# A change to a kernel

A Trainium2 kernel in raw Bass. Each change is traced through the code before it is run; then its result is given, and at the end why.

## The inputs

From the reference program:

~~~python
D_MODEL = 1024
BATCH = 1
SEQ = 512
DEPTH = 1
HEAD_DIM = 64
NSA_HEADS = 8
NSA_KV_HEADS = 2
SWA_HEADS = 8
SWA_KV_HEADS = 2
N_HEADS = NSA_HEADS + SWA_HEADS
MIX_WIDTH = N_HEADS * HEAD_DIM
CMP_LEN = 32
CMP_STRIDE = 16
CMP_HIDDEN = 128
SEL_LEN = 64
N_SEL = 16
NSA_WINDOW = 512
NSA_Q_BLOCK = 64
SWA_WINDOW = 128
SWA_Q_BLOCK = 128
D_FF = 2816
CONV_W = 3
PLE_DIM = 256
RMS_EPS = 1e-6
NEG_INF = -1e30
FORCE_BONUS = 1e6
NSA_Q_W = NSA_HEADS * HEAD_DIM
NSA_KV_W = NSA_KV_HEADS * HEAD_DIM
NSA_GATE_W = 3 * NSA_HEADS
SWA_Q_W = SWA_HEADS * HEAD_DIM
SWA_KV_W = SWA_KV_HEADS * HEAD_DIM
IN_SPLITS = [NSA_Q_W] + [NSA_KV_W] * 6 + [NSA_GATE_W, SWA_Q_W, SWA_KV_W, SWA_KV_W]
IN_WIDTH = sum(IN_SPLITS)
IN_SPLIT_POINTS = [int(v) for v in np.cumsum(IN_SPLITS)[:-1]]
DEPTH_2 = 2
CTX_LEN = 256
GRID_W = 64
N_MIXERS = 2
N_LAYERS_A = (DEPTH_2 + 1) // 2
N_LAYERS_B = DEPTH_2 // 2
BRANCH_WIDTH = D_MODEL
DA_HEAD_DIM = 64
DA_HEADS = BRANCH_WIDTH // (2 * DA_HEAD_DIM)
def setup_inputs(seed=0):
    out = dict(first_inputs(seed))
    for name, value in second_inputs(seed + 1).items():
        if name != "x":
            out[name + "_2"] = value
    return out
def setup_inputs(seed=0):
    import zlib
    import numpy as np
    out = dict(_drawn_inputs(seed))
    spreads = {}
    factors = {'cmp_pe_k': 8.0,
     'cmp_pe_v': 5.615,
     'attn_post_g': 3.562,
     'mlp_pre_g': 3.393,
     'conv_b': 8.0,
     'mlp_post_g': 5.152,
     'ada_b_2': 4.837,
     'pre_g_2': 3.731,
     'post_g_2': 4.706,
     'a_lambda_2': 3.996,
     'a_subln_g_2': 6.148,
     'b_qk_g_2': 8.0}
    for name, (base, spread) in spreads.items():
        noise = np.random.default_rng([zlib.crc32(name.encode()), seed]).standard_normal(out[name].shape)
        drawn = base * np.exp(spread * noise) if base else spread * noise
        out[name] = __import__('jax').numpy.asarray(drawn.astype(out[name].dtype))
    for name, factor in factors.items():
        out[name] = (out[name] * factor).astype(out[name].dtype)
    return out
~~~

## The kernel

This version passes the check below. Parts that the changes do not touch are left out, as marked.

~~~python
import math
import numpy as np
import concourse.bass as bass
from concourse import mybir
F32 = mybir.dt.float32
F32R = mybir.dt.float32r
I32 = mybir.dt.int32
ALU = mybir.AluOpType
ACT = mybir.ActivationFunctionType
AX = mybir.AxisListType
P = 128
S = 512
C = 256
D = 1024
KD = D // P
TX, TC = S // P, C // P
TA = TX + TC
T6 = TA * P
HD = 64
GD = 128
GROUPS, PER_G = 2, 4
NCMP, CMP_W = 31, 32
# ... lines 23 to 47 left out
    def up(self, event=None, by=1):
        self.n += by
        if event is not None:
            self.seen[event] = self.n
        return self.h, by
    def at(self, event):
        if self.known is None:
            return self.h, 1
        return self.h, self.known[self.name][event]
# ... lines 57 to 80 left out
class Memory:
    def __init__(self, nc, offset):
        self.nc, self.offset = nc, offset
    def tile(self, name, shape, dtype=F32):
        t = self.nc.alloc_sbuf_tensor_at(name, shape, dtype, offset=self.offset)
        self.offset += -(-4 * math.prod(shape[1:]) // 32) * 32
        return t
class Kernel:
    def __init__(self, nc, ins, outs, known):
        self.nc, self.ins, self.outs = nc, ins, outs
        self.sig = {n: Signal(nc, n, known) for n in SIGNALS}
# ... lines 92 to 103 left out
    def lay_memory(self):
        nc = self.nc
        self.ps = nc.alloc_psum_tensor("ps", [P, 8, 512], F32)
        m = Memory(nc, -(-nc.sbuf_base // 32) * 32)
        self.w_raw = m.tile("w_raw", [P, 2, 2, 512])
        self.w_hi, self.w_lo = m.tile("w_hi", [P, 2, KD, 512], F32R), m.tile("w_lo", [P, 2, KD, 512], F32R)
# ... lines 110 to 116 left out
        base = m.offset
# ... lines 118 to 121 left out
        after_h = m.offset
# ... lines 123 to 126 left out
        self.rows1 = Memory(nc, after_h).tile("rows1", [P, TX, D])
        self.y2 = Memory(nc, after_h + 4 * TX * D).tile("y2", [P, 2, D])
# ... lines 129 to 134 left out
        late = Memory(nc, at_k)
        self.x2, self.post1 = late.tile("x2", [P, TX, D]), late.tile("post1", [P, D])
# ... lines 137 to 158 left out
        late = Memory(nc, after_k)
        self.first_ff = late.tile("w_first_hi", [P, KD, 512], F32R), late.tile("w_first_lo", [P, KD, 512], F32R)
# ... lines 161 to 166 left out
        m = Memory(nc, after_h)
        self.h6 = m.tile("h6_hi", [P, KD, T6], F32R), m.tile("h6_lo", [P, KD, T6], F32R)
        after_h6 = m.offset
        self.prow, self.pcol = m.tile("p_rows", [P, TX, PE_IN]), m.tile("p_cols", [P, KP, S])
        self.wple, self.th = m.tile("w_ple", [P, KP, D]), m.tile("gate_tanh", [P, 2, 512])
# ... lines 172 to 178 stand in the diff
        assert m.offset <= after_h
        m = Memory(nc, base)
# ... lines 181 to 192 stand in the diff
        self.cosa, self.sina, self.lamt = m.tile("cos_a", [P, TX, HD // 2]), m.tile("sin_a", [P, TX, HD]), m.tile("lam", [P, 8])
# ... lines 194 to 200 stand in the diff
        self.gq, self.gk = tables.tile("gq", [P, GD]), tables.tile("gk", [P, GD])
        self.at8 = m.tile("p8_turned", [P, TA, 256])
        self.qcos, self.qsin = m.tile("q_cos", [P, TX, GD]), m.tile("q_sin", [P, TX, GD])
        self.v8 = m.tile("v8", [P, TA, 256])
        self.k8 = m.tile("k8_hi", [P, 2, T6], F32R), m.tile("k8_lo", [P, 2, T6], F32R)
        self.q8 = m.tile("q8_hi", [P, 2, 2, S], F32R), m.tile("q8_lo", [P, 2, 2, S], F32R)
# ... lines 207 to 214 left out
    def list_weights(self):
        ins, w = self.ins, []
# ... lines 217 to 238 left out
        for i in range(2):
            w.append((("q8", i), [(0, 512, b_in[:, i * 512:(i + 1) * 512])], 0, KD))
            c = D + 512 + i * 512
            w.append((("z8", i), [(0, 512, b_in[:, c:c + 512])], 0, KD))
# ... lines 243 to 254 stand in the diff
        return self.acc1[:, j, :, :] if (layer, j) < (0, EARLY_MOD) else self.acc
    def xin(self):
        return self.ins["x"].rearrange("(t p) d -> p t d", p=P)
    def ctx_in(self):
        return self.ins["ctx_2"].rearrange("(t p) d -> p t d", p=P)
    def row(self, v):
        return v.rearrange("(a n) -> a n", a=1).partition_broadcast(P)
# ... lines 262 to 266 left out
def sp_program(k, sp):
    s = k.sig
    for t in range(TX):
        sp.dma_start(k.rows1[:, t, :], k.xin()[:, t, :]).then_inc(*s[f"x_in{t}"].up("x", 16))
    pair = 0
    for tile, pieces, row0, chunks in k.weights:
        for q in range(0, chunks, 2):
# ... lines 274 to 276 left out
            for c0, n, src in pieces:
                rows = src[row0 + q * P:row0 + (q + 2) * P, :].rearrange("(c p) n -> p c n", p=P)
                sp.dma_start(k.w_raw[:, r, :, c0:c0 + n], rows).then_inc(*s[f"w_loaded{r}"].up(pair, 16))
            pair += 1
    sp.wait_ge(*s["prod"].at(("z8", 7)))
    sp.wait_ge(*s["gate_out"].at(2))
    sp.wait_ge(*s["x_out"].at(("7", TX - 1)))
    sp.dma_start(k.post9[:, :], k.row(k.gate_dram[2, :])).then_inc(*s["post9_in"].up("all", 16))
# ... lines 285 to 287 left out
def product_behind(tile):
    what = tile[0]
    if what == "kv":
        return ("kv", 0, 3) if tile[1] == 0 else ("v", TX - 1)
    if what in ("q", "ff"):
        return (*tile, 3)
    if what in ("o", "gate", "out1"):
        return (what, TX - 1, tile[1])
    if what == "out0":
        return (what, TA - 1, tile[1])
    if what == "down":
        return (*tile, TX - 1)
    if what == "head":
        return ("z", tile[1], 1)
    if what == "q8":
        return ("row8", 2 * tile[1] + 1, TX - 1)
    return ("kv8", TX + 1) if what == "kv8" else ("z8", 4 * tile[1] + 3)
# ... lines 305 to 314 left out
def pool_program(k, pool):
    s = k.sig
    pool.memset(k.ones[:, :], 1.0).then_inc(*s["ones_set"].up("ones"))
    for t in range(TX):
        if t % 2 == 0:
            pool.wait_ge(*s["rms"].at(("x1", t + 1)))
        pool.tensor_scalar(k.rows1[:, t, :], k.rows1[:, t, :], k.stat[:, 1, t:t + 1], None, ALU.mult).then_inc(*s["scaled"].up(("x1", t)))
    pair = 0
    for i, (tile, pieces, row0, chunks) in enumerate(k.weights):
        if i == 2:
# ... lines 325 to 342 stand in the diff
            if q == 0:
                s["w_split"].seen[tile] = s["w_split"].n
            pair += 1
# ... lines 346 to 352 left out
def pe_cols(k, pe, cols, tile, chunks, bank, c0, event, n=S):
# ... lines 354 to 357 left out
    m.then_inc(*k.sig["prod"].up(event))
def pe_rows(k, pe, cols, tile, chunks, t, bank, c0, n, event, out0=0, start=True, stop=True, k0=0):
    for c in range(chunks):
        if c % 2 == 0:
            pe.wait_ge(*split_at(k, tile, c))
        a = [x[:, k0 + c, t * P:(t + 1) * P] for x in cols]
        m = three(pe, k.ps[:, bank, out0:out0 + n], a, k.hl(tile, c, c0, n), start and c == 0, stop and c == chunks - 1)
    m.then_inc(*k.sig["prod"].up(event))
def pe_turn(k, pe, row, bank, g, event):
    for j in range(4):
        c = (4 * g + j) * P
        m = pe.transpose(k.ps[:, bank, j * P:(j + 1) * P], row[:, c:c + P], k.ident[:, :])
    m.then_inc(*k.sig["turn_ps"].up(event))
# ... lines 371 to 374 left out
class Quad:
# ... lines 376 to 386 left out
    def place(self, e):
        return self.slots[e // self.per_bank], (e % self.per_bank) * self.w
# ... lines 389 to 403 left out
HEAD_TILES = (0, 1, TX, TX + 1, 2, 3)
# ... lines 405 to 408 left out
def beside_units(hd):
    rows = [("row", hd + 1, t) for t in range(TA)] if hd < 7 else []
    return rows[0:TX] + [("z", hd, j) for j in range(2)] + rows[TX:]
def bank_order():
    units = [("row", 0, 3)]
# ... lines 414 to 430 left out
def beside8(n):
    pair, i = n // 8, n % 8
# ... lines 433 to 436 left out
    return ("out1", 0, i // 2 - 2), range(3 * (i % 2), 3 * (i % 2) + 3)
def done_beside8(n):
    if n == 0 or n > 28:
        return None
# ... lines 441 to 457 stand in the diff
OUT1_BANK = (5, 0, 2, 5)
def pe_program(k, pe):
    pe_block_one_attention(k, pe)
# ... lines 461 to 468 left out
def pe_block_one_attention(k, pe):
    s = k.sig
    pe.wait_ge(*s["consts"].at("all"))
    for t in range(TX):
        pe.wait_ge(*s["scaled"].at(("x1", t)))
        for g in range(2):
            if t >= 2:
                pe.wait_ge(*s["turn_lo"].at(("h1", t - 2, g)))
            pe_turn(k, pe, k.rows1[:, t, :], 4 + 2 * (t % 2) + g, g, ("h1", t, g))
    pe.wait_ge(*s["turn_lo"].at(("h1", TX - 1, 1)))
    for c in range(KD):
        if c % 2 == 0:
            pe.wait_ge(*split_at(k, ("kv", 0), c))
        for j in range(4):
            m = three(pe, k.ps[:, j, :], k.hl(("kv", 0), c, j * P, P), [x[:, c, :] for x in k.h1], c == 0, c == KD - 1)
            if c == KD - 1:
                m.then_inc(*s["prod"].up(("kv", 0, j)))
# ... lines 486 to 494 left out
    m.then_inc(*s["prod"].up("gcol"))
# ... lines 496 to 559 left out
    for e, c0 in q.heads(slot):
# ... lines 561 to 564 left out
def pe_quad_turn(k, pe, qs, q, i):
# ... lines 566 to 573 left out
    for e in range(PER_G):
# ... lines 575 to 577 left out
        else:
            slot, c0 = q.place(e)
# ... lines 580 to 603 left out
    for slot in slots_behind(qs, -1):
# ... lines 605 to 615 left out
def pe_mod_sum(k, pe, layer, j, bank, c0=0):
# ... lines 617 to 635 left out
def pe_project_out(k, pe):
    s = k.sig
    def turn_out(t):
        pe.wait_ge(*s["scaled"].at(("out1", t)))
        if t == 0:
            pe.wait_ge(*s["o_lo"].at(6 * TX - 1))
        for g in range(2):
            if t > 0:
                pe.wait_ge(*s["turn_lo"].at(("h2", t - 1, g)))
            pe_turn(k, pe, k.rows1[:, t, :], 6 + g, g, ("h2", t, g))
# ... lines 646 to 705 left out
def pe_gate(k, pe):
# ... lines 707 to 724 left out
    def turn_out(t):
        row = k.y4[:, t, :] if t < TX else k.ctx5[:, t - TX, :]
        pe.wait_ge(*s["scaled"].at(("h6", t)))
        for g in range(2):
            if not outs:
                pe.wait_ge(*(s["end_copied"].at(2) if g == 0 else s["pcol"].at(1)))
            else:
                pe.wait_ge(*s["turn_tmp"].at(("h6", outs[-1], g)))
            pe_turn(k, pe, row, 6 + g, g, ("h6", t, g))
        outs.append(t)
# ... lines 735 to 784 left out
    for unit in beside_units(hd):
        kind, h, t = unit
        bank, i = head_bank(k, unit), k.bank_order.index(unit)
# ... lines 788 to 830 left out
def pe_head_at(k, pe, hd, i, j):
# ... lines 832 to 838 left out
    for a, c in enumerate(head_turns(i)[j]):
        c0 = c * P if HEAD_TILES[i] < TX else (c - TX) * P
# ... lines 841 to 853 left out
def pe_heads(k, pe):
    s = k.sig
    for t in range(TA):
        if t == 3:
            pe.wait_ge(*s["turn_lo"].at(("h6", TX - 1, 1)))
# ... lines 859 to 863 left out
    for hd in range(8):
# ... lines 865 to 873 left out
        for n in range(12):
# ... lines 875 to 877 left out
            late = tile_behind(hd, n)
# ... lines 879 to 888 left out
        for _ in beside:
# ... lines 890 to 894 left out
def pe_out0(k, pe):
    s = k.sig
    def turn_out(t):
        pe.wait_ge(*s["scaled"].at(("out3", t)))
# ... lines 899 to 905 stand in the diff
            pe.wait_ge(*s["added"].at(("y3", t - 2)))
        for nh in range(2):
# ... lines 908 to 919 stand in the diff
    if before is not None:
        pe.wait_ge(*s["qk_lo"].at(before))
    for e in range(2):
        for a in range(2):
            m = pe.transpose(k.ps[:, 7, (2 * e + a) * P:(2 * e + a + 1) * P], x[:, e, a, :], k.ident[:, :])
    m.then_inc(*s["turned8"].up(event))
# ... lines 926 to 929 left out
def pe_product8(k, pe, unit, chunks):
    s, bank = k.sig, bank8(unit)
    for c in chunks:
# ... lines 933 to 936 left out
        if unit[0] == "row8":
            _, pair, t = unit
            tile, c0 = ("q8", pair // 2), pair % 2 * 256
            out, a = k.ps[:, bank, 0:256], [x[:, c, t * P:(t + 1) * P] for x in k.h6]
            b = k.hl(tile, c, c0, 256)
        elif unit[0] == "z8":
            tile, c0 = ("z8", unit[1] // 4), unit[1] % 4 * P
            out, a, b = k.ps[:, bank, :], k.hl(tile, c, c0, P), [x[:, c, 0:S] for x in k.h6]
        else:
            _, t, nh = unit
            tile = ("out1", nh)
            if c == 0:
                pe.wait_ge(*s["y_lo"].at(("g", 5)))
# ... lines 950 to 953 left out
        if c == KD - 1:
            m.then_inc(*s["prod"].up(unit))
def pe_scores8(k, pe, n):
# ... lines 957 to 963 stand in the diff
        pe.wait_ge(*s["exped"].at(n - 1))
    for i, (x, kk) in enumerate(((0, 0), (0, 1), (1, 0))):
        for b in range(2):
            m = pe.matmul(k.ps[:, b, 0:384], k.q8[x][:, pair % 2, e, t * P:(t + 1) * P], k.k8[kk][:, pair // 2, b * 384:(b + 1) * 384],
# ... lines 968 to 978 left out
def pe_values8(k, pe, i):
# ... lines 980 to 983 left out
    for c in range(TA):
        m = pe.matmul(k.ps[:, 2 + h % 2, i % 2 * 256:i % 2 * 256 + 256], k.v8[:, c, h // 4 * GD:(h // 4 + 1) * GD], k.at8[:, c, :],
                      start=c == 0, stop=c == TA - 1)
    m.then_inc(*s["valued"].up(i))
def pe_grouped(k, pe):
# ... lines 989 to 999 stand in the diff
    pe_turn8(k, pe, (0, 1), k.rot8, ("kv8", TX + 1))
    whole(("row8", 0, 3))
    pe_turn8(k, pe, (0, 3), k.rot8, (0, 1))
# ... lines 1003 to 1008 left out
        unit, chunks = beside8(n)
# ... lines 1010 to 1016 left out
def pe_out1(k, pe):
    s = k.sig
    def part(t, nh, chunks):
        for c in chunks:
            if c % 2 == 0:
                pe.wait_ge(*split_at(k, ("out1", nh), c))
            m = three(pe, k.ps[:, OUT1_BANK[t] + nh, :], [x[:, c, t * P:(t + 1) * P] for x in k.g8], k.hl(("out1", nh), c, 0, 512), c == 0, c == KD - 1)
            if c == KD - 1:
                m.then_inc(*s["prod"].up(("out1", t, nh)))
    pe_unit_turn8(k, pe, 31, 0)
    pe.wait_ge(*s["y_lo"].at(("g", 6)))
# ... lines 1028 to 1035 left out
    pe.wait_ge(*s["y_lo"].at(("g", 7)))
# ... lines 1037 to 1039 left out
    for t in range(2, TX):
        if t == 3:
            pe.wait_ge(*s["added"].at(("y4", 0)))
        for nh in range(2):
            part(t, nh, range(KD))
def act_turn(k, act, hi, bank, event, gain=None):
    s = k.sig
    act.wait_ge(*s["turn_ps"].at(event))
    if gain is None:
        act.activation(hi, k.chunks(bank), ACT.Copy, scale=1.0).then_inc(*s["turn_hi"].up(event))
# ... lines 1050 to 1053 left out
def act_turn_shifted(k, act, hi, tmp, bank, event, before, gain, shift):
    s = k.sig
    act.wait_ge(*s["turn_ps"].at(event))
    if before is not None:
        act.wait_ge(*s["turn_lo"].at(before))
# ... lines 1059 to 1064 left out
def act_squares(k, act, x, junk, i, event):
    act.activation(junk[:, :], x, ACT.Square, accum_out=k.halves[:, 0, i:i + 1]).then_inc(*k.sig["sq"].up(event))
def act_scale(k, act, out, x, i, event):
    act.activation(out, x, ACT.Copy, scale=k.stat[:, 1, i:i + 1]).then_inc(*k.sig["scaled"].up(event))
# ... lines 1069 to 1079 left out
    s, ins = k.sig, k.ins
# ... lines 1081 to 1115 left out
    for _ in early[0]:
# ... lines 1117 to 1128 left out
    for _ in range(2):
# ... lines 1130 to 1136 left out
    for _ in early[1]:
# ... lines 1138 to 1184 left out
        before = quad_of(qs, slot - SLOTS_P)
        act.wait_ge(*s["b_turned"].at((before.n, len(before.chunks) - 1)))
    for e, c0 in q.heads(slot):
# ... lines 1188 to 1193 left out
def act_quad_copy(k, act, qs, q, i):
    s, n = k.sig, turn_number(qs, q.n, i)
    rows = CMP_W if q.chunks[i][0] == "cmp" else P
# ... lines 1197 to 1199 left out
    act.copy(k.pt1[0:rows, n % 3, :], k.ps[0:rows, 4 + n % 2, :]).then_inc(*s["b_pt"].up(n))
# ... lines 1201 to 1212 left out
    for slot in slots_behind(qs, -1):
# ... lines 1214 to 1246 left out
def act_project_out(k, act):
    s = k.sig
    last = quads()[-1]
    act.wait_ge(*s["b_scored"].at(last.slots[-1]))
# ... lines 1251 to 1287 stand in the diff
    act.wait_ge(*s["x_out"].at(("1", TX - 1)))
    act.dma_start(k.conv[:, 0:3, :], k.ins["conv_w"]).then_inc(*s["conv_in"].up("all", 16))
    act.dma_start(k.conv[:, 3, :], k.ins["conv_b"]).then_inc(*s["conv_in"].up("all", 16))
    act.wait_ge(*s["conv_in"].at("all"))
    mod = None
    for j in range(N_FT):
        if j % 2 == 0 and j < N_FT - 1:
            mod = act_mod_loads(k, act, *GATE_UP_MOD[j // 2], 2)
        for e in range(2):
            f = 2 * j + e
            a_ps, u_ps, ce = k.ps[:, ff_bank(j, 2 * e), :], k.ps[:, ff_bank(j, 2 * e + 1), :], k.c[:, e, :]
            act.wait_ge(*s["prod"].at(("ff", j, 2 * e)))
# ... lines 1300 to 1303 left out
            act.activation(a_ps, ce, ACT.Square, scale=GELU_A).then_inc(*s["ff_sq"].up((j, e)))
# ... lines 1305 to 1318 left out
def act_down(k, act):
    s = k.sig
    act_mod_end(k, act, 0)
    act.wait_ge(*s["prod"].at(("ff", N_FT - 1, 3)))
    act.dma_start(k.post4[:, :], k.row(k.ins["mlp_post_g"])).then_inc(*s["post4_in"].up("all", 16))
# ... lines 1324 to 1326 left out
    for nh in range(2):
# ... lines 1328 to 1333 left out
        for t in range(TX):
            act.wait_ge(*s["prod"].at(("down", nh, 3, t)))
            half = k.y4[:, t, nh * 512:(nh + 1) * 512]
            act.activation(half, k.ps[:, t, :], ACT.Square, accum_out=k.squares_y[:, t, nh:nh + 1]).then_inc(*s["act_step"].up())
# ... lines 1338 to 1340 left out
def act_gate(k, act):
# ... lines 1342 to 1349 left out
    def turn_out(t):
        gain, shift = k.modulated(0, t)
        for g in range(2):
            ks = slice(4 * g, 4 * g + 4)
            act_turn_shifted(k, act, k.h6[0][:, ks, t * P:(t + 1) * P], k.tmp5[:, g, :], 6 + g, ("h6", t, g),
                             ("h6", outs[-1], g) if outs else None, gain[:, ks], shift[:, ks])
        outs.append(t)
# ... lines 1357 to 1399 left out
    bank = head_bank(k, ("row", hd, t))
# ... lines 1401 to 1416 left out
    for unit in beside_units(hd):
        kind, h, t = unit
        bank = head_bank(k, unit)
# ... lines 1420 to 1447 left out
def act_head_exp(k, act, hd, n):
# ... lines 1449 to 1462 left out
    act.activation(folded(k.p6[:, i % 2 if sub == 0 else 2, 0:w], bs), bank_view(k, bs, P, cols), ACT.Exp, bias=f[:, sub:sub + 1], scale=-1.0,
                   accum_out=f[:, 2 + sub:3 + sub]).then_inc(*s["head_exped"].up((hd, n)))
# ... lines 1465 to 1468 left out
    pair = i // 2
# ... lines 1470 to 1473 left out
def act_heads(k, act):
# ... lines 1475 to 1479 left out
    act.dma_start(k.p6[:, 0, 0:4 * HD], k.row(k.ins["a_lambda_2"])).then_inc(*s["tabs_in"].up("all", 16))
# ... lines 1481 to 1487 left out
    for hd in range(8):
# ... lines 1489 to 1492 left out
        for n in range(12):
            late = tile_behind(hd, n)
# ... lines 1495 to 1511 left out
            if hd == 7 and n >= 5:
                act.wait_ge(*s["prod"].at(("z", 7, 1)))
                if n == 11:
                    act.wait_ge(*s["head_y"].at(6))
                act.activation(k.h6[0][:, n - 5, :], k.y6[:, n - 5, :], ACT.Copy, scale=1.0).then_inc(*s["y_hi"].up(n - 5))
        for _ in beside:
# ... lines 1518 to 1523 left out
    act.activation(k.h6[0][:, 7, :], k.z6[:, :], ACT.Copy, scale=1.0).then_inc(*s["y_hi"].up(7))
def act_out0(k, act):
    s = k.sig
    act.wait_ge(*s["head_valued"].at((7, 2)))
    act.wait_ge(*s["x_out"].at(("4", TX - 1)))
    act.wait_ge(*s["gate_out"].at(2))
    act.dma_start(k.post7[:, 0, :], k.row(k.gate_dram[0, :])).then_inc(*s["post7_in"].up("all", 16))
    act.dma_start(k.post7[:, 1, :], k.row(k.gate_dram[1, :])).then_inc(*s["post7_in"].up("all", 16))
    for t in range(TX):
        act.dma_start(k.x7[:, t, :], k.x_dram[:, t, :]).then_inc(*s[f"x7_in{t}"].up("x", 16))
    act.dma_start(k.x7[:, TX:TA, :], k.ctx_in()).then_inc(*s["x7_in4"].up("x", 16))
    def turn_out(t):
        gain, shift = k.modulated(1, t)
        for g in range(2):
# ... lines 1538 to 1565 stand in the diff
    act.activation(hi.rearrange("p a (e n) -> p a e n", e=2), k.ps[:, 7, :].rearrange("p (e a n) -> p a e n", e=2, a=2), ACT.Copy,
                   scale=1.0).then_inc(*s["qk_hi"].up(event))
def act_read8(k, act, unit):
    s, bank = k.sig, bank8(unit)
    act.wait_ge(*s["prod"].at(unit))
    if unit[0] == "row8":
# ... lines 1572 to 1578 stand in the diff
    s, pair, e, t, f = k.sig, n // 8, n // 4 % 2, n % 4, k.st8[:, n % 4, :]
    act.wait_ge(*s["least"].at(n))
    if n >= 2:
        act.wait_ge(*s["turned"].at((n - 2, 1)))
    act.activation(folded(k.p8[:, n % 2, :], [0, 1]), bank_view(k, [0, 1], P, 384), ACT.Exp, bias=f[:, 1:2],
                   scale=k.ss8[:, pair % 2, 1, 2 * t + e:2 * t + e + 1], accum_out=f[:, 2:3]).then_inc(*s["exped"].up(n))
# ... lines 1585 to 1591 left out
             k.ps[:, 4, 0:P * len(c)].rearrange("p (c n) -> p c n", n=P)).then_inc(*s["pt"].up((n, j)))
def act_y8(k, act, h):
    s = k.sig
    act.wait_ge(*s["gated"].at(h))
# ... lines 1596 to 1616 stand in the diff
    query_turned(0, 1)
    act_read8(k, act, ("row8", 0, 3))
    query_turned(0, 3)
    for n in range(32):
# ... lines 1621 to 1625 left out
        unit = done_beside8(n)
# ... lines 1627 to 1632 left out
def act_out1(k, act):
# ... lines 1634 to 1638 left out
    for t in range(TX):
        act_add(k, act, "y4", t, k.x9, k.y9[:, t % 2, :], OUT1_BANK[t], None, ("out1", t, 1), None)
        act.wait_ge(*s["added"].at(("y4", t)))
        act.dma_start(out[:, t, :], k.x9[:, t, :]).then_inc(*s["out_out"].up(t, 16))
def dve_rsqrt_steps(k, dve, out, ssq, count, event):
# ... lines 1644 to 1646 left out
    if s["rms"].n > 0:
        dve.wait_ge(*s["rms"].now())
# ... lines 1649 to 1656 left out
    for i in range(3):
# ... lines 1658 to 1667 left out
        else:
            m.then_inc(*s["rms"].up(event))
        yield
def dve_rsqrt(k, dve, out, ssq, count, event):
    for _ in dve_rsqrt_steps(k, dve, out, ssq, count, event):
# ... lines 1673 to 1675 left out
def dve_turn(k, dve, hi, lo, bank, event, gain=None):
# ... lines 1677 to 1679 left out
        dve.tensor_tensor(lo, k.chunks(bank), hi, ALU.subtract).then_inc(*s["turn_lo"].up(event))
# ... lines 1681 to 1687 left out
    dve.tensor_tensor(lo, tmp.rearrange("p (k n) -> p k n", k=4), hi, ALU.subtract).then_inc(*s["turn_lo"].up(event))
# ... lines 1689 to 1714 left out
    for _ in dve_mod_steps(k, dve, 0, 0, 3):
# ... lines 1716 to 1741 left out
    for _ in dve_mod_steps(k, dve, 0, 1, 3):
# ... lines 1743 to 1808 left out
    for e, c0 in q.heads(slot):
# ... lines 1810 to 1816 left out
def dve_quad_scale(k, dve, qs, q):
# ... lines 1818 to 1828 left out
    for e in range(PER_G):
        slot, c0 = q.place(e)
# ... lines 1831 to 1840 left out
    for slot in slots_behind(qs, -1):
# ... lines 1842 to 1849 left out
        for slot in slots_behind(qs, q.n):
# ... lines 1851 to 1880 left out
def dve_mod_sum(k, dve, layer, j, bank, c0=0):
# ... lines 1882 to 1902 left out
    for name, event in loads:
# ... lines 1904 to 1909 left out
    dve.tensor_tensor(x[:, t, :], x[:, t, :], yt, ALU.add).then_inc(*s["added"].up((tag, t)))
def dve_last(k, dve, tag, t):
    dve.wait_ge(*k.sig["sq"].at((tag, "x", t)))
    dve_inverse_rms(k, dve, 2 * t + 3, 2 * t + 4, (tag, "x", t))
def dve_project_out(k, dve):
    s = k.sig
    def turn_out(t):
        for g in range(2):
            ks = slice(4 * g, 4 * g + 4)
            dve_turn(k, dve, *(x[:, ks, t * P:(t + 1) * P] for x in k.h1), 6 + g, ("h2", t, g), gain=k.gx[:, 1, ks])
# ... lines 1920 to 1957 left out
        for _ in dve_mod_steps(k, dve, *b, 3):
# ... lines 1959 to 1964 left out
def dve_gate(k, dve):
# ... lines 1966 to 1977 left out
    def turn_out(t):
        for g in range(2):
            ks = slice(4 * g, 4 * g + 4)
            dve_turn_shifted(k, dve, *(x[:, ks, t * P:(t + 1) * P] for x in k.h6), k.tmp5[:, g, :], ("h6", t, g))
# ... lines 1982 to 2012 left out
def dve_rope(k, dve, out, t1, t2, x, cos, sin, half):
    s = k.sig
    n = x.shape[1]
    shape = [P, n, half]
    a = sin.rearrange("p (o n) -> p o n", o=1)
    if s["dve_step"].n > 0:
        dve.wait_ge(*s["dve_step"].now())
    dve.tensor_tensor(t1.rearrange("p v (a n) -> p v a n", a=2), x.rearrange("p v (a n) -> p v a n", a=2),
                      cos.rearrange("p (o u n) -> p o u n", o=1, u=1).to_broadcast([P, n, 2, half]), ALU.mult)
    dve.tensor_tensor(t2[:, :, 0:half], x[:, :, half:2 * half], a[:, :, 0:half].to_broadcast(shape), ALU.mult)
    dve.tensor_tensor(t2[:, :, half:2 * half], x[:, :, 0:half], a[:, :, half:2 * half].to_broadcast(shape), ALU.mult).then_inc(*s["dve_step"].up())
    dve.wait_ge(*s["dve_step"].now())
    if len(out.shape) == 3:
        return dve.tensor_tensor(out, t1, t2, ALU.add)
    dve.tensor_tensor(out[:, :, 1, :], t1, t2, ALU.add).then_inc(*s["dve_step"].up())
    dve.wait_ge(*s["dve_step"].now())
    return dve.tensor_tensor(out[:, :, 0, :], t1, t2, ALU.add)
# ... lines 2030 to 2046 left out
    for unit in beside_units(hd):
        kind, h, t = unit
        bank = head_bank(k, unit)
# ... lines 2050 to 2091 left out
def dve_heads(k, dve):
# ... lines 2093 to 2108 left out
    for hd in range(8):
# ... lines 2110 to 2113 left out
        for n in range(12):
# ... lines 2115 to 2125 left out
            if hd == 7 and n >= 5:
                dve.wait_ge(*s["y_hi"].at(n - 5))
                dve.tensor_tensor(k.h6[1][:, n - 5, :], k.y6[:, n - 5, :], k.h6[0][:, n - 5, :], ALU.subtract).then_inc(*s["y_lo"].up(n - 5))
        for _ in beside:
# ... lines 2130 to 2134 left out
    dve.tensor_tensor(k.h6[1][:, 7, :], k.z6[:, :], k.h6[0][:, 7, :], ALU.subtract).then_inc(*s["y_lo"].up(7))
def dve_out0(k, dve):
    s = k.sig
    def turn_out(t):
        for g in range(2):
            ks = slice(4 * g, 4 * g + 4)
            dve_turn_shifted(k, dve, *(x[:, ks, t * P:(t + 1) * P] for x in k.h6), k.tmp7[:, g, :], ("h8", t, g))
    for t in range(TA):
        if t >= 2:
# ... lines 2144 to 2151 stand in the diff
    rstd = k.ssk[:, 1, 4 * i:4 * i + 4]
    dve.wait_ge(*s["raw_sq"].at(("kv8", 2 * i + 1)))
    dve_rsqrt(k, dve, rstd, k.ssk[:, 0, 4 * i:4 * i + 4], GD, ("kv8", i))
    dve.wait_ge(*s["rms"].at(("kv8", i)))
    dve.wait_ge(*s["raw_in"].at(2 * i + 1))
    for e in range(2):
        t, x = 2 * i + e, k.raw8[:, i, e, :, :]
        for a in range(2):
            m = dve.scalar_tensor_tensor(x[:, a, :], x[:, a, :], rstd[:, 2 * e + a:2 * e + a + 1], k.gk[:, :], ALU.mult, ALU.mult)
        if t < TX:
# ... lines 2162 to 2168 stand in the diff
            m.then_inc(*step.up())
def dve_turned8(k, dve, hi, lo, event):
    s = k.sig
    hi, lo = (x.rearrange("p a (e n) -> p a e n", e=2) for x in (hi, lo))
    dve.wait_ge(*s["qk_hi"].at(event))
    dve.tensor_tensor(lo, k.ps[:, 7, :].rearrange("p (e a n) -> p a e n", e=2, a=2), hi, ALU.subtract).then_inc(*s["qk_lo"].up(event))
def dve_read8(k, dve, unit):
    s, step, bank = k.sig, k.sig["dve_step"], bank8(unit)
    if unit[0] == "z8":
        h = unit[1]
        dve.wait_ge(*s["silu_th"].at(h))
        dve.scalar_tensor_tensor(k.z8[:, h, :], k.z8[:, h, :], 1.0, k.ps[:, bank, :], ALU.add, ALU.mult).then_inc(*s["silu"].up(h))
        return
    _, pair, t = unit
    half = GD // 2
    x = k.ps[:, bank, 0:256].rearrange("p (a n) -> p a n", a=2)
    cos, sin = (y[:, t:t + 1, :] for y in (k.qcos, k.qsin))
    out, other = k.rot8[:, t % 2, :, :], k.rot8b
    dve.wait_ge(*s["raw_sq"].at((pair, t)))
    if t % 2 == 0 and (pair, t) != (0, 0):
        dve.wait_ge(*s["turned8"].at((pair, 1) if t == 2 else (pair - 1, 3)))
    dve.wait_ge(*step.now())
    dve.wait_ge(*s["roped8"].now())
    dve.tensor_tensor(out, x, cos.to_broadcast([P, 2, GD]), ALU.mult)
    dve.tensor_tensor(other[:, :, 0:half], x[:, :, half:GD], sin[:, :, 0:half].to_broadcast([P, 2, half]), ALU.mult)
    dve.tensor_tensor(other[:, :, half:GD], x[:, :, 0:half], sin[:, :, half:GD].to_broadcast([P, 2, half]), ALU.mult).then_inc(*step.up())
    dve.wait_ge(*step.now())
    dve.tensor_tensor(out, out, other[:, :, :], ALU.add).then_inc(*s["roped8"].up((pair, t)))
def dve_most8(k, dve, n):
    s, pair, e, t, f = k.sig, n // 8, n // 4 % 2, n % 4, k.st8[:, n % 4, :]
    if n % 8 == 0:
        dve.wait_ge(*s["rms"].at(("q8", pair)))
# ... lines 2201 to 2203 left out
    dve.tensor_scalar(f[:, 1:2], f[:, 0:1], k.ss8[:, pair % 2, 1, 2 * t + e:2 * t + e + 1], -1.0, ALU.mult, ALU.mult).then_inc(*s["least"].up(n))
# ... lines 2205 to 2210 left out
def dve_gate8(k, dve, h):
# ... lines 2212 to 2214 left out
    dve.scalar_tensor_tensor(k.z8[:, h, :], k.ps[:, 2 + h % 2, :], 0.5, k.z8[:, h, :], ALU.mult, ALU.mult).then_inc(*s["gated"].up(h))
def dve_y8(k, dve, h):
    s = k.sig
    dve.wait_ge(*s["y_hi"].at(("g", h)))
    dve.tensor_tensor(k.g8[1][:, h, :], k.z8[:, h, :], k.g8[0][:, h, :], ALU.subtract).then_inc(*s["y_lo"].up(("g", h)))
def dve_roots8(k, dve, pair):
    x = k.ss8[:, pair % 2, :, :]
    return dve_rsqrt_steps(k, dve, x[:, 1, :], x[:, 0, :], GD, ("q8", pair))
def dve_grouped(k, dve):
# ... lines 2224 to 2231 stand in the diff
                      k.gq[:, :].rearrange("p (o a n) -> p o a n", o=1, a=2).to_broadcast([P, TX, 2, half]), ALU.mult)
    gains = k.gq[:, :].rearrange("p (o n) -> p o n", o=1)
    dve.tensor_tensor(k.qsin[:, :, 0:half], k.sinb[:, :, 0:half], gains[:, :, half:GD].to_broadcast([P, TX, half]), ALU.mult)
    dve.tensor_tensor(k.qsin[:, :, half:GD], k.sinb[:, :, half:GD], gains[:, :, 0:half].to_broadcast([P, TX, half]), ALU.mult).then_inc(*step.up())
    def key_turned(t):
        dve_turned8(k, dve, *(x[:, :, (t - 1) * P:(t + 1) * P] for x in k.k8), ("kv8", t))
    def query_turned(pair, t):
        dve_turned8(k, dve, *(x[:, pair % 2, :, (t - 1) * P:(t + 1) * P] for x in k.q8), (pair, t))
# ... lines 2240 to 2247 stand in the diff
    query_turned(0, 1)
    dve_read8(k, dve, ("row8", 0, 3))
    for _ in dve_roots8(k, dve, 0):
# ... lines 2251 to 2256 left out
        unit = done_beside8(n)
# ... lines 2258 to 2319 left out
    ins = {n: nc.dram_tensor("in_" + n, a.shape, mybir.dt.from_np(a.dtype), kind="ExternalInput").ap()
           for n, a in arrays.items()}
# ... lines 2322 to 2329 left out
    for _ in range(2):
# ... lines 2331 to 2334 left out
~~~

## The check

Each version is built for the chip and then run in the instruction-level simulator with its race detector on. The run must end, and the outputs must be finite and agree with the reference within bounds. A version can fail by a data race, a semaphore race, a deadlock, NaN or inf, wrong values, a read of memory that it has not written, or a refusal by the build. The simulator fills memory that was never written with NaN and refuses most reads of bytes that still belong to an earlier tile.

## Change 1, to the kernel above

~~~diff
--- before.py
+++ after.py
@@ -172,7 +172,7 @@
         self.ctx5, self.junk5 = m.tile("ctx5", [P, TC, D]), m.tile("junk5", [P, D])
         self.x4b, self.tmp5 = m.tile("x4b", [P, D]), m.tile("tmp5", [P, 2, 512])
         m = Memory(nc, base)
-        self.rows6 = Memory(nc, base).tile("rows6", [P, TA, D])
+        self.rows6 = Memory(nc, base).tile("rows6", [P, 2, D])
         self.y6, self.p6 = m.tile("y6", [P, 7, T6]), m.tile("p6", [P, 3, T6])
         self.v6, self.z6 = m.tile("v6", [P, 2, TA, P]), m.tile("z6", [P, T6])
         self.rot, self.rot2 = m.tile("rot6", [P, 4, 2, HD]), m.tile("rot6b", [P, 4, HD])
@@ -181,12 +181,15 @@
         self.g8hi = m.tile("g8_hi", [P, 8, S], F32R)
         self.z8 = Memory(nc, m.offset).tile("z8", [P, 8, S])
         self.g8 = self.g8hi, m.tile("g8_lo", [P, 8, S], F32R)
-        self.raw8 = Memory(nc, m.offset).tile("raw8", [P, 3, 2, 2, GD])
         self.p8 = m.tile("p8", [P, 2, T6])
         self.rot8, self.rot8b = m.tile("rot8", [P, 2, 2, GD]), m.tile("rot8b", [P, 2, GD])
         self.junk8, self.st8 = m.tile("junk8", [P, GD]), m.tile("st8", [P, 4, 8])
-        self.ss8, self.ssk = m.tile("ss8", [P, 2, 2, 8]), m.tile("ssk", [P, 2, 12])
+        self.ss8 = m.tile("ss8", [P, 2, 2, 8])
         assert m.offset <= after_h
+        m = Memory(nc, base + 8 * D)
+        self.junkk, self.ssk = m.tile("junk_k", [P, GD]), m.tile("ssk", [P, 2, 12])
+        m = Memory(nc, after_h - 32768)
+        self.first_kv8 = m.tile("w_kv8_hi", [P, KD, 512], F32R), m.tile("w_kv8_lo", [P, KD, 512], F32R)
         m = Memory(nc, after_h6)
         self.q6, self.k6 = m.tile("q6", [P, 2, 2, T6], F32R), m.tile("k6_hi", [P, 2, 2, T6], F32R)
         self.k6lo, self.at6 = m.tile("k6_lo", [P, 2, 2, T6], F32R), m.tile("p6_turned", [P, TA, 256])
@@ -194,7 +197,10 @@
         self.st6 = m.tile("st6", [P, 4, 8])
         m = Memory(nc, after_h6)
         self.x7, self.post7 = m.tile("x7", [P, TA, D]), m.tile("post7", [P, 2, D])
+        late = Memory(nc, m.offset)
         self.y7, self.tmp7 = m.tile("y7", [P, 2, D]), m.tile("tmp7", [P, 2, 512])
+        self.raw8, self.rotk, self.rotkb = late.tile("raw8", [P, 3, 2, 2, GD]), late.tile("rotk", [P, 2, GD]), late.tile("rotkb", [P, 2, GD])
+        assert late.offset <= m.offset - 4096
         m = Memory(nc, after_h6)
         tables = Memory(nc, m.offset)
         self.cosb, self.sinb = tables.tile("cos_b", [P, TX, GD // 2]), tables.tile("sin_b", [P, TX, GD])
@@ -243,12 +249,16 @@
         for nh in range(2):
             w.append((("out1", nh), [(0, 512, ins["w_out_2"][1][:, nh * 512:(nh + 1) * 512])], 0, KD))
         self.weights = w
-        self.slot = {name: i % 2 for i, (name, *_) in enumerate(w)}
+        self.own = {("ff", 0): self.first_ff, ("kv8",): self.first_kv8}
+        turns = [name for name, *_ in w if name not in self.own]
+        self.slot = {name: i % 2 for i, name in enumerate(turns)}
+        self.before_in_slot = {name: turns[i - 2] if i >= 2 else None for i, name in enumerate(turns)}
     def hl(self, tile, k, c0, n):
-        if tile == ("ff", 0):
-            return tuple(x[:, k, c0:c0 + n] for x in self.first_ff)
-        s = self.slot[tile]
-        return self.w_hi[:, s, k, c0:c0 + n], self.w_lo[:, s, k, c0:c0 + n]
+        return tuple(x[:, k, c0:c0 + n] for x in self.place(tile))
+    def place(self, tile):
+        if tile in self.own:
+            return self.own[tile]
+        return self.w_hi[:, self.slot[tile], :, :], self.w_lo[:, self.slot[tile], :, :]
     def pieces(self, layer, j):
         return self.piece1 if (layer, j) < (0, EARLY_MOD) else self.piece
     def accs(self, layer, j):
@@ -325,18 +335,23 @@
             pool_zero_keys(k, pool)
         width = max(c0 + n for c0, n, _ in pieces)
         for q in range(0, chunks, 2):
-            r, slot = pair % 2, i % 2
+            r = pair % 2
             raw = k.w_raw[:, r, :, 0:width]
-            hi, lo = k.w_hi[:, slot, q:q + 2, 0:width], k.w_lo[:, slot, q:q + 2, 0:width]
-            if tile == ("ff", 0):
-                hi, lo = (x[:, q:q + 2, 0:width] for x in k.first_ff)
+            hi, lo = (x[:, q:q + 2, 0:width] for x in k.place(tile))
             pool.wait_ge(*s[f"w_loaded{r}"].at(pair))
-            if q == 0 and tile == ("ff", 0):
-                pool.wait_ge(*s["o_lo"].at(6 * TX - 1))
-            elif q == 0 and i >= 2:
-                pool.wait_ge(*s["prod"].at(product_behind(k.weights[i - (4 if tile == ("ff", 2) else 2)][0])))
-            if q == 0 and tile == ("ff", 1):
-                pool.wait_ge(*s["rms"].at(("y1", "x", TX - 1)))
+            if q == 0:
+                if tile == ("ff", 0):
+                    pool.wait_ge(*s["o_lo"].at(6 * TX - 1))
+                elif tile == ("kv8",):
+                    pool.wait_ge(*s["y_lo"].at(7))
+                elif k.before_in_slot[tile] is not None:
+                    pool.wait_ge(*s["prod"].at(product_behind(k.before_in_slot[tile])))
+                if tile == ("ff", 1):
+                    pool.wait_ge(*s["rms"].at(("y1", "x", TX - 1)))
+                if tile == ("q8", 0):
+                    pool.wait_ge(*s["rms"].at(("y3", "x", TA - 1)))
+                if tile == ("z8", 0):
+                    pool.wait_ge(*s["roped8"].at(("kv8", TX + 1)))
             pool.tensor_scalar(hi, raw, 1.0, 0.0, ALU.mult, ALU.add).then_inc(*s["pool_step"].up())
             pool.wait_ge(*s["pool_step"].now())
             pool.tensor_tensor(lo, raw, hi, ALU.subtract).then_inc(*s["w_split"].up(pair))
@@ -441,17 +456,15 @@
     unit, chunks = beside8(n - 1)
     return unit if chunks[-1] == KD - 1 else None
 def bank8_order():
-    units = [("kv8", TX), ("kv8", TX + 1)] + [("row8", 0, t) for t in range(TX)]
+    units = [("row8", 0, t) for t in range(TX)]
     for n in range(32):
         unit, chunks = beside8(n)
         if chunks[0] == 0:
             units.append(unit)
     return units
 def bank8(unit):
-    return unit[1] if unit[0] == "kv8" and unit[1] < TX else 5 + bank8_order().index(unit) % 2
+    return (4, 5, 0, 1, 2, 3)[unit[1]] if unit[0] == "kv8" else 5 + bank8_order().index(unit) % 2
 def read8(unit):
-    if unit[0] == "kv8":
-        return [("v8", unit[1])]
     return [("roped8", unit[1:])] if unit[0] == "row8" else [("silu", unit[1])]
 def key_turns(j):
     return range(0, 4) if j == 0 else range(4, TA)
@@ -899,7 +912,7 @@
         for g in range(2):
             if t > 0:
                 pe.wait_ge(*s["turn_tmp"].at(("h8", t - 1, g)))
-            pe_turn(k, pe, k.rows6[:, t, :], 6 + g, g, ("h8", t, g))
+            pe_turn(k, pe, k.rows6[:, t % 2, :], 6 + g, g, ("h8", t, g))
     pe.wait_ge(*s["y_lo"].at(7))
     for t in range(TA):
         if t >= 2:
@@ -908,12 +921,13 @@
             pe_rows(k, pe, k.h6, ("out0", nh), KD, t, 2 * (t % 2) + nh, 0, 512, ("out0", t, nh))
             if t >= 2 and nh == 0:
                 turn_out(t - 2)
-    turn_out(TA - 2)
     for t in range(TX):
         pe.wait_ge(*s["turn_lo"].at(("h8", t, 1)))
-        pe.wait_ge(*s["added"].at(("y3", TA - 2 + t // 2)))
-        pe_rows(k, pe, k.h6, ("kv8",), KD, t, t, 0, 512, ("kv8", t))
-    turn_out(TA - 1)
+        if t == 2:
+            pe.wait_ge(*s["added"].at(("y3", TA - 2)))
+        pe_rows(k, pe, k.h6, ("kv8",), KD, t, bank8(("kv8", t)), 0, 512, ("kv8", t))
+        if t in (0, 2):
+            turn_out(TA - 2 + t // 2)
 def pe_turn8(k, pe, event, x, before):
     s = k.sig
     pe.wait_ge(*s["roped8"].at(event))
@@ -957,7 +971,7 @@
     s, pair, e, t = k.sig, n // 8, n // 4 % 2, n % 4
     if n == 0:
         pe.wait_ge(*s["qk_lo"].at(("kv8", TX + 1)))
-        pe.wait_ge(*s["v8"].at(3))
+        pe.wait_ge(*s["v8"].at(TA - 1))
     if n % 8 in (0, 2):
         pe.wait_ge(*s["qk_lo"].at((pair, n % 8 + 1)))
     if n > 0:
@@ -989,11 +1003,16 @@
     s = k.sig
     def whole(unit):
         pe_product8(k, pe, unit, range(KD))
-    for t in (TX, TX + 1):
-        pe.wait_ge(*s["turn_lo"].at(("h8", TA - 1, 1)))
+    for t in range(TX, TA):
+        pe.wait_ge(*s["turn_lo"].at(("h8", t, 1)))
+        pe.wait_ge(*s["added"].at(("y3", TA - 1)))
         pe_rows(k, pe, k.h6, ("kv8",), KD, t, bank8(("kv8", t)), 0, 512, ("kv8", t))
-        pe_turn8(k, pe, ("kv8", 1 if t == TX else 3), k.raw8[:, t - TX, :, :, :], None if t == TX else ("kv8", 1))
+        if t == TX:
+            pe.wait_ge(*s["turn_tmp"].at(("h8", TA - 1, 1)))
+            pe_turn8(k, pe, ("kv8", 1), k.raw8[:, 0, :, :, :], None)
+    pe.wait_ge(*s["v8"].at(1))
     whole(("row8", 0, 0))
+    pe_turn8(k, pe, ("kv8", 3), k.raw8[:, 1, :, :, :], ("kv8", 1))
     whole(("row8", 0, 1))
     pe_turn8(k, pe, ("kv8", TX + 1), k.raw8[:, 2, :, :, :], ("kv8", 3))
     whole(("row8", 0, 2))
@@ -1251,37 +1270,40 @@
     act.dma_start(k.post1[:, :], k.row(k.ins["attn_post_g"])).then_inc(*s["post1_in"].up("all", 16))
     for t in range(TX):
         act.dma_start(k.x2[:, t, :], k.xin()[:, t, :]).then_inc(*s[f"x2_in{t}"].up("x", 16))
+    def rows(t):
+        return k.rows1[:, t, :]
     def turn_out(t):
         for g in range(2):
             act_turn(k, act, k.h1[0][:, 4 * g:4 * g + 4, t * P:(t + 1) * P], 6 + g, ("h2", t, g), gain=k.gx[:, 1, 4 * g:4 * g + 4])
     for t in range(TX):
         if t >= 2:
             turn_out(t - 2)
-        act_add(k, act, "y1", t, k.x2, k.y2[:, t % 2, :], 2 * (t % 2), k.rows1, ("o", t, 1), "out1")
+        act_add(k, act, "y1", t, k.x2, k.y2[:, t % 2, :], 2 * (t % 2), rows, ("o", t, 1), "out1")
         act.wait_ge(*s["added"].at(("y1", t)))
         act.dma_start(k.x_dram[:, t, :], k.x2[:, t, :]).then_inc(*s["x_out"].up(("1", t), 16))
     turn_out(TX - 2)
-    act_last(k, act, "y1", TX - 1, k.x2, k.rows1, "out1")
+    act_last_squares(k, act, "y1", TX - 1, k.x2, rows)
+    act_last_scale(k, act, "y1", TX - 1, k.x2, rows, "out1")
     turn_out(TX - 1)
 def act_add(k, act, tag, t, x, yt, bank, rows, prod, scaled):
     s = k.sig
     before = rows is not None and t > 0
     if before:
         act.wait_ge(*s["added"].at((tag, t - 1)))
-        act_squares(k, act, x[:, t - 1, :], rows[:, t - 1, :], 2 * (t - 1) + 3, (tag, "x", t - 1))
+        act_squares(k, act, x[:, t - 1, :], rows(t - 1), 2 * (t - 1) + 3, (tag, "x", t - 1))
     act.wait_ge(*s["prod"].at(prod))
     if t >= 2:
         act.wait_ge(*s["added"].at((tag, t - 2)))
     act_squares(k, act, k.ps[:, bank:bank + 2, :].rearrange("p b n -> p (b n)"), yt, 2 * t, (tag, "y", t))
     if before:
         act.wait_ge(*s["rms"].at((tag, t)))
-        act_scale(k, act, rows[:, t - 1, :], x[:, t - 1, :], 2 * t + 1, (scaled, t - 1))
-def act_last(k, act, tag, t, x, rows, scaled):
-    s = k.sig
-    act.wait_ge(*s["added"].at((tag, t)))
-    act_squares(k, act, x[:, t, :], rows[:, t, :], 2 * t + 3, (tag, "x", t))
-    act.wait_ge(*s["rms"].at((tag, "x", t)))
-    act_scale(k, act, rows[:, t, :], x[:, t, :], 2 * t + 3, (scaled, t))
+        act_scale(k, act, rows(t - 1), x[:, t - 1, :], 2 * t + 1, (scaled, t - 1))
+def act_last_squares(k, act, tag, t, x, rows):
+    act.wait_ge(*k.sig["added"].at((tag, t)))
+    act_squares(k, act, x[:, t, :], rows(t), 2 * t + 3, (tag, "x", t))
+def act_last_scale(k, act, tag, t, x, rows, scaled):
+    act.wait_ge(*k.sig["rms"].at((tag, "x", t)))
+    act_scale(k, act, rows(t), x[:, t, :], 2 * t + 3, (scaled, t))
 def act_gate_up(k, act):
     s = k.sig
     act.wait_ge(*s["turn_ps"].at(("h2", TX - 1, 1)))
@@ -1538,28 +1560,40 @@
             ks = slice(4 * g, 4 * g + 4)
             act_turn_shifted(k, act, k.h6[0][:, ks, t * P:(t + 1) * P], k.tmp7[:, g, :], 6 + g, ("h8", t, g),
                              ("h8", t - 1, g) if t > 0 else None, gain[:, ks], shift[:, ks])
+    def rows(t):
+        return k.rows6[:, t % 2, :]
     for t in range(TA):
         if t >= 2:
             turn_out(t - 2)
-        act_add(k, act, "y3", t, k.x7, k.y7[:, t % 2, :], 2 * (t % 2), k.rows6, ("out0", t, 1), "out3")
+        if t == TX:
+            act.wait_ge(*s["x_out"].at(("7", 1)))
+            act.dma_start(k.cosb[:, :, :], k.ins["cos_b"]).then_inc(*s["tabb_in"].up("all", 16))
+            act.dma_start(k.sinb[:, :, :], k.ins["sin_b"]).then_inc(*s["tabb_in"].up("all", 16))
+            act.dma_start(k.gq[:, :], k.row(k.ins["b_qk_g_2"][0:GD])).then_inc(*s["tabb_in"].up("all", 16))
+            act.dma_start(k.gk[:, :], k.row(k.ins["b_qk_g_2"][GD:2 * GD])).then_inc(*s["tabb_in"].up("all", 16))
+        act_add(k, act, "y3", t, k.x7, k.y7[:, t % 2, :], 2 * (t % 2), rows, ("out0", t, 1), "out3")
         if t < TX:
             act.wait_ge(*s["added"].at(("y3", t)))
             act.dma_start(k.x_dram[:, t, :], k.x7[:, t, :]).then_inc(*s["x_out"].up(("7", t), 16))
+    act_last_squares(k, act, "y3", TA - 1, k.x7, rows)
     turn_out(TA - 2)
-    act_last(k, act, "y3", TA - 1, k.x7, k.rows6, "out3")
+    act_last_scale(k, act, "y3", TA - 1, k.x7, rows, "out3")
+    act.wait_ge(*s["x_out"].at(("7", TX - 1)))
+    for t in range(2):
+        act_keys8(k, act, t)
     turn_out(TA - 1)
 def act_keys8(k, act, t):
     s, bank = k.sig, bank8(("kv8", t))
     act.wait_ge(*s["prod"].at(("kv8", t)))
     act.copy(k.raw8[:, t // 2, t % 2, :, :], k.ps[:, bank, 0:256].rearrange("p (a n) -> p a n", a=2)).then_inc(*s["raw_in"].up(t))
-    act_squares8(k, act, bank, k.ssk[:, 0, 2 * t:2 * t + 2], ("kv8", t))
+    act_squares8(k, act, bank, k.junkk, k.ssk[:, 0, 2 * t:2 * t + 2], ("kv8", t))
     act.copy(k.v8[:, t, :], k.ps[:, bank, 256:512]).then_inc(*s["v8"].up(t))
-def act_squares8(k, act, bank, out, event):
+def act_squares8(k, act, bank, junk, out, event):
     s = k.sig
     for a in range(2):
         if s["raw_sq"].n > 0:
             act.wait_ge(*s["raw_sq"].now())
-        act.activation(k.junk8[:, :], k.ps[:, bank, a * GD:(a + 1) * GD], ACT.Square, accum_out=out[:, a:a + 1]).then_inc(*s["raw_sq"].up(event))
+        act.activation(junk[:, :], k.ps[:, bank, a * GD:(a + 1) * GD], ACT.Square, accum_out=out[:, a:a + 1]).then_inc(*s["raw_sq"].up(event))
 def act_turned8(k, act, hi, event):
     s = k.sig
     act.wait_ge(*s["turned8"].at(event))
@@ -1572,7 +1606,7 @@
         _, pair, t = unit
         if pair >= 2:
             act.wait_ge(*s["exped"].at(8 * pair - 9))
-        act_squares8(k, act, bank, k.ss8[:, pair % 2, 0, 2 * t:2 * t + 2], unit[1:])
+        act_squares8(k, act, bank, k.junk8, k.ss8[:, pair % 2, 0, 2 * t:2 * t + 2], unit[1:])
     else:
         act.activation(k.z8[:, unit[1], :], k.ps[:, bank, :], ACT.Tanh, scale=0.5).then_inc(*s["silu_th"].up(unit[1]))
 def act_exp8(k, act, n):
@@ -1596,21 +1630,16 @@
     act.activation(k.g8[0][:, h, :], k.z8[:, h, :], ACT.Copy, scale=1.0).then_inc(*s["y_hi"].up(("g", h)))
 def act_grouped(k, act):
     s = k.sig
-    act.wait_ge(*s["turn_lo"].at(("h8", TA - 1, 1)))
-    act.wait_ge(*s["x_out"].at(("7", TX - 1)))
-    act.dma_start(k.cosb[:, :, :], k.ins["cos_b"]).then_inc(*s["tabb_in"].up("all", 16))
-    act.dma_start(k.sinb[:, :, :], k.ins["sin_b"]).then_inc(*s["tabb_in"].up("all", 16))
-    act.dma_start(k.gq[:, :], k.row(k.ins["b_qk_g_2"][0:GD])).then_inc(*s["tabb_in"].up("all", 16))
-    act.dma_start(k.gk[:, :], k.row(k.ins["b_qk_g_2"][GD:2 * GD])).then_inc(*s["tabb_in"].up("all", 16))
     def key_turned(t):
         act_turned8(k, act, k.k8[0][:, :, (t - 1) * P:(t + 1) * P], ("kv8", t))
     def query_turned(pair, t):
         act_turned8(k, act, k.q8[0][:, pair % 2, :, (t - 1) * P:(t + 1) * P], (pair, t))
-    for t in range(TA):
+    for t in range(2, TA):
         act_keys8(k, act, t)
-    key_turned(1)
+        if t == TX:
+            key_turned(1)
+    act_read8(k, act, ("row8", 0, 0))
     key_turned(3)
-    act_read8(k, act, ("row8", 0, 0))
     act_read8(k, act, ("row8", 0, 1))
     key_turned(TX + 1)
     act_read8(k, act, ("row8", 0, 2))
@@ -2144,8 +2173,10 @@
             turn_out(t - 2)
         dve_add(k, dve, "y3", t, k.x7, k.y7[:, t % 2, :], 2 * (t % 2), k.post7[:, t // TX, :], t > 0,
                 (("post7_in", "all"), (f"x7_in{min(t, TX)}", "x")))
+    dve_last(k, dve, "y3", TA - 1)
     turn_out(TA - 2)
-    dve_last(k, dve, "y3", TA - 1)
+    dve.wait_ge(*s["tabb_in"].at("all"))
+    dve_keys8(k, dve, 0)
     turn_out(TA - 1)
 def dve_keys8(k, dve, i):
     s, step = k.sig, k.sig["dve_step"]
@@ -2162,7 +2193,7 @@
             m.then_inc(*step.up())
             if s["roped8"].n > 0:
                 dve.wait_ge(*s["roped8"].now())
-            m = dve_rope(k, dve, x, k.rot8[:, 0, :, :], k.rot8b[:, :, :], x, k.cosb[:, t, :], k.sinb[:, t, :], GD // 2)
+            m = dve_rope(k, dve, x, k.rotk[:, :, :], k.rotkb[:, :, :], x, k.cosb[:, t, :], k.sinb[:, t, :], GD // 2)
         if e == 1:
             m.then_inc(*s["roped8"].up(("kv8", t)))
         elif t < TX:
@@ -2224,8 +2255,6 @@
     s = k.sig
     step = s["dve_step"]
     half = GD // 2
-    dve.wait_ge(*s["tabb_in"].at("all"))
-    dve_keys8(k, dve, 0)
     dve.tensor_scalar(k.gq[:, :], k.gq[:, :], GD ** -0.5, None, ALU.mult).then_inc(*s["gq_ready"].up("gq"))
     dve.wait_ge(*s["gq_ready"].at("gq"))
     dve.tensor_tensor(k.qcos[:, :, :].rearrange("p t (a n) -> p t a n", a=2), k.cosb[:, :, :].rearrange("p t (o n) -> p t o n", o=1).to_broadcast([P, TX, 2, half]),
@@ -2240,8 +2269,8 @@
     dve_keys8(k, dve, 1)
     key_turned(1)
     dve_keys8(k, dve, 2)
+    dve_read8(k, dve, ("row8", 0, 0))
     key_turned(3)
-    dve_read8(k, dve, ("row8", 0, 0))
     dve_read8(k, dve, ("row8", 0, 1))
     key_turned(TX + 1)
     dve_read8(k, dve, ("row8", 0, 2))
~~~

### Trace

1. Hunks in order.
 - Layout: `rows6` shrinks from 6 rows to 2. `raw8` leaves the `g8` region; `junkk`, `ssk` move to `base + 8 * D`; `first_kv8` takes the last 32768 bytes below `after_h`. `raw8`, `rotk`, `rotkb` are laid over `y7`.
 - Weights: `own`, `slot`, `before_in_slot`, `place` replace the parity of `i`. Pool gets new first-chunk waits for `kv8`, `("q8", 0)`, `("z8", 0)`.
 - Banks: kv8 products take banks 4,5,0,1,2,3; `bank8_order` loses two units.
 - PE: `turn_out(4)`, `turn_out(5)` sit between kv8 products; the grouped phase is reordered; `n == 0` waits `v8` at TA-1.
 - ACT: `act_last` is split; `rows` is a function; the table DMAs move to `t == TX` behind `x_out` at `("7", 1)`; keys 0 and 1 run early.
 - DVE: `dve_last`, `dve_keys8(0)` and the `tabb_in` wait move up; rope scratch becomes `rotk`/`rotkb`.

2. Space below `after_h`. The heads' tiles take 21504+9216+6144+3072+2048+1024 = 43008 bytes from `base`, so `first_kv8` starts at `base`+10240 or higher. `rows6` ends at 8192 and `ssk` at 8192+512+96 = 8800. No overlap. `z8`, `rot8`, `junk8` do overlap `first_kv8`, but are first written behind a `row8` or later product, and TensorE finishes matmuls in program order, so every kv8 matmul is done.

3. Does Pool write `first_kv8` over live head data? It waits `y_lo` at 7, whose DVE subtraction reads `z6` last. That value follows the final value products, so `v6`, `p6` and `y6` are finished. Closed.

4. Slots. With `ff0` and `kv8` removed, each tile waits for the product of `turns[i - 2]`, and slot is `i % 2` over the same list, so reuse and wait agree. `("q8", 0)` waits for `out0` 0, `("z8", 0)` for `out0` 1. PE reaches `row8` with only `("q8", 0)` needed; `("z8", 0)` waits for `roped8` of kv8 5, which needs nothing from z8. No cycle there. The order of `lay_memory` and `list_weights` in `__init__` is left out.

5. `rows6` of two rows. `act_add(t)` writes row (t-1)%2, last used by turn t-3. ACT has run `turn_out(t-2)` before it, waiting `turn_ps` of h8 t-2. For t=5 it writes slot 0 (row 4), whose previous user, turn 2, is done. `act_last_squares` writes slot 1 (row 5) after ACT's `turn_out(3)`. Closed.

6. Deadlock around the tail. PE: kv8 0, turn 4, kv8 1, kv8 2, turn 5, kv8 3. ACT: squares 5, turn 4, scale 5, keys 0, keys 1, turn 5. DVE: last, turn 4, keys8(0), turn 5. Turn 4 needs `scaled` 4, made in `act_add(5)`. Keys 1 needs kv8 1, before PE's turn 5. ACT's turn 5 needs DVE's turn 4, issued before `dve_keys8(0)`. The chain advances.

7. Banks. kv8 0,1 use 4,5, outside `out0`'s 0-3 and turns' 6,7. kv8 2,3 use 0,1 after `added` of y3 4; kv8 4,5 use 2,3 after `added` of y3 5. `row8` 0 uses bank 5 behind `v8` at 1, the last ACT read of it. Bank 6 is behind `turn_lo` h8 5, and bank 7 behind `turn_tmp` h8 5. Scores in 0,1 and values in 2,3 are behind `v8` at TA-1. No collision.

8. `raw8` over `y7`. 6144+1024+1024 = 8192, exactly `y7`, and `tmp7` is clear. ACT writes `raw8` only after `act_last_squares` waited `added` of y3 5. Low `q8` of pair 0 covers `raw8[2]` and `rotk`, but is written after `turned8` (0,1), later than PE's transpose of `raw8[2]`. Closed.

9. Tables over `x7`. From `after_h6`, `cosb`+`sinb`+`gq`+`gk` = 1024+2048+512+512 = 4096 bytes, which is `x7[:, 0, :]`. Among its readers is the DMA `k.x_dram[:, 0, :]` from `k.x7[:, 0, :]`. The guard is `act.wait_ge(*s["x_out"].at(("7", 1)))`.
 Which increments can meet it? Each trip t<TX ends with `.then_inc(*s["x_out"].up(("7", t), 16))`, all on one semaphore. With N before the first, thresholds are N+16, N+32, N+48, N+64. At t==4 ACT has issued all four DMAs; between trip 3's DMA and the wait stands only `turn_out(2)`, which awaits no DMA. So the wait for N+32 is issued with stores 2 and 3 possibly in flight.
 The Trainium skill's DMA page says each DMA raises its semaphore by one per finished engine, that completion is not FIFO per issuing engine, and that two DMAs in flight on one semaphore can let a wait pass before the earlier has landed. Partial counts of stores 1, 2 and 3 can make up N+32 while store 0 is still reading row 0.

10. Does another wait order store 0 first? `added`, `rms`, `turn_ps` and `turn_lo` come from compute engines and none waits for `x_out`. No printed line holds store 2 or 3 until 0 and 1 end. The earlier form waited only for `("7", TX - 1)`, the full N+64, which no partial sum can reach; other printed `x_out` waits also name the last store, and the row loads use one semaphore per row (`x7_in{t}`). The later wait for `("7", TX - 1)` comes after the table DMAs and does not help. The question stays open as a fault.

11. Later `x7` rows: `v8` (bytes 10240-16384) and `qcos` are written after the full `("7", TX - 1)` wait, directly or through `raw_sq`. Those are ordered.

12. Weighing. Layout, banks, slots and the reordered handshakes close. The one fault is the intermediate-count wait on `x_out`, shared by four outstanding DMAs. It exists in issue order on every run, and a race detector would meet it as a wait that different increments can satisfy. The forecast is a semaphore race, with the reservation that the detector may treat DMAs of one queue as ordered.

Verdict before the run: it fails with a semaphore race (chance of passing: 25 in 100).

### Result

The version failed with a semaphore race.

~~~text
SemaphoreRace: Activation (I-13165) waits for semaphore $139 x_out >= 160, which can be met by Activation (I-13091) (incremented it to 144), Activation (I-13099) (incremented it to 160) and also by Activation (I-13122) (incremented it to 176), Activation (I-13147) (incremented it to 192): on hardware the wait may pass after either.
~~~

## Trying a fix

Step 9 found it. The threshold 160 is ("7", 1), its N being 128. Stores 0 and 1 bring 144 and 160, stores 2 and 3 bring 176 and 192. One repair is to wait for the total, ("7", TX - 1), before the table DMAs; no other printed `x_out` wait names a middle store.

~~~diff
--- before.py
+++ after.py
@@ -1567,5 +1567,5 @@
             turn_out(t - 2)
         if t == TX:
-            act.wait_ge(*s["x_out"].at(("7", 1)))
+            act.wait_ge(*s["x_out"].at(("7", TX - 1)))
             act.dma_start(k.cosb[:, :, :], k.ins["cos_b"]).then_inc(*s["tabb_in"].up("all", 16))
             act.dma_start(k.sinb[:, :, :], k.ins["sin_b"]).then_inc(*s["tabb_in"].up("all", 16))
~~~

At `t == TX` all four stores are issued, and 192 needs all 64 of their increments, so row 0 is free before `cosb` to `gk` land on it. The stores wait for nothing that ACT issues later, so no cycle appears. The table DMAs stay ahead of `act_add` and keys 0 and 1 stay early. The remaining risk is a fault later in the overlaid tiles, hidden by this stop; the printed spans and handshakes show none. Chance of passing: 85 in 100.

The patched version passed the check.

The run confirms that the full count closes the race, and shows no second fault; the patched version was not run on a chip. The patch cures the fault: row 0 is free before its bytes are overwritten. It gives up the overlap of the table loads with stores 2 and 3 that the change aimed at; the tables do not touch the rows of stores 1 to 3. A semaphore of its own for store 0, like `x7_in{t}` for the loads, would wait for less.

## Why change 1 failed

An increment that a wait does not count is safe when ordered after the wait, or after the increments it counted; those of stores 2 and 3 are neither. The Trainium skill's DMA page describes that hazard for two DMAs in flight on one semaphore. Before the change, the table loads stood behind the full count. What a chip would do was not run: table bytes that landed before store 0 had read row 0 would go to `x_dram`. Within one ring a later packet's write comes after an earlier packet's read, so such a loss needs the two packets to be on different engines.

The trace in hindsight. Step 9 decided it, with step 10 excluding another ordering. In step 1, the bytes that `raw8` leaves are those of `p8`, behind `g8_lo`, rather than those of `g8` itself. Step 4's predecessors and step 10's "No printed line" rest partly on left-out code. The result settles the doubt in step 12 whether the detector orders DMAs of one queue: it does not order these. The layout, bank and handshake closures of steps 2 to 8 and 11 agree with the pass of the patched version in the simulator, which proves nothing for a chip.

To carry over. When a change adds a wait for an intermediate count on a semaphore shared by several DMAs, check which of them are already issued at the wait: it is sound where every increment that it does not count is ordered after the wait, or after the increments that it counts.
